# A change to a kernel

A Trainium2 kernel in Tile. Each change is traced through the code before it is run; then its result is given, and at the end why.

## The inputs

From the reference program:

~~~python
D_MODEL = 1024
BATCH = 1
SEQ = 1024
DEPTH = 1
CTX_LEN = 256
GRID_W = 64
N_MIXERS = 3
ALPHA = (2 * DEPTH) ** 0.25
BETA = (8 * DEPTH) ** -0.25
LN_EPS = 1e-6
RMS_EPS = 1e-6
N_MOD = 6
FFN_HIDDEN = -(-8 * D_MODEL // (3 * 256)) * 256
POOL_WINDOWS = (2, 4, 8, 16)
N_POOL_GROUPS = len(POOL_WINDOWS)
POOL_GROUP_DIM = D_MODEL // N_POOL_GROUPS
HGRN_HEAD_DIM = 128
HGRN_HEADS = D_MODEL // HGRN_HEAD_DIM
HGRN_CHUNK = 64
NA_HEAD_DIM = 64
NA_HEADS = D_MODEL // NA_HEAD_DIM
NA_ROWS = 8
NA_COLS = 16
NA_QBLOCK = 16
NA_KBAND = 32
N_POOL_LAYERS = len(range(0, DEPTH, N_MIXERS))
N_HGRN_LAYERS = len(range(1, DEPTH, N_MIXERS))
N_NA_LAYERS = len(range(2, DEPTH, N_MIXERS))
kernel_name = 'hybrid_pool_hgrn2_natten_dit_trunk'
_drawn_inputs = setup_inputs
def setup_inputs(seed: int = 0) -> dict:
    key = jax.random.key(seed)
    ks = jax.random.split(key, 20)
    D = D_MODEL
    F = FFN_HIDDEN
    GD = POOL_GROUP_DIM
    def nrm(k, shape, s):
        return jax.random.normal(k, shape, jnp.float32) * s
    return {
        'x': nrm(ks[0], (BATCH, SEQ, D), 1.0),
        'c': nrm(ks[1], (BATCH, D), 1.0),
        'ctx': nrm(ks[2], (BATCH, CTX_LEN, D), 1.0),
        'c_ctx': nrm(ks[3], (D,), 1.0),
        'mod_w': nrm(ks[4], (DEPTH, D, N_MOD * D), 0.5 * D ** -0.5),
        'mod_b': nrm(ks[5], (DEPTH, N_MOD * D), 0.02),
        'ln_g': 1.0 + nrm(ks[6], (DEPTH, 2, D), 0.02),
        'ln_b': nrm(ks[7], (DEPTH, 2, D), 0.02),
        'ffn_w_in': nrm(ks[8], (DEPTH, D, 2 * F), D ** -0.5),
        'ffn_w_out': nrm(ks[9], (DEPTH, F, D), BETA * F ** -0.5),
        'pool_w': nrm(ks[10], (N_POOL_LAYERS, N_POOL_GROUPS, GD, GD), BETA * GD ** -0.5),
        'pool_scale': 1.0 + nrm(ks[11], (N_POOL_LAYERS, D), 0.02),
        'hgrn_w_in': nrm(ks[12], (N_HGRN_LAYERS, D, 5 * D), D ** -0.5),
        'hgrn_lb_logits': 1.0 + nrm(ks[13], (2, DEPTH, D), 0.02),
        'hgrn_norm_w': 1.0 + nrm(ks[14], (N_HGRN_LAYERS, D), 0.02),
        'hgrn_w_out': nrm(ks[15], (N_HGRN_LAYERS, D, D), BETA * D ** -0.5),
        'na_w_qkv': nrm(ks[16], (N_NA_LAYERS, D, 3 * D), D ** -0.5),
        'na_rpb': nrm(ks[17], (N_NA_LAYERS, NA_HEADS, 2 * NA_ROWS - 1, 2 * NA_COLS - 1), 0.02),
        'na_w_out': nrm(ks[18], (N_NA_LAYERS, D, D), BETA * D ** -0.5),
    }
def setup_inputs(seed=0):
    import zlib
    import numpy as np
    out = dict(_drawn_inputs(seed))
    spreads = {}
    factors = {'mod_b': 4.471, 'pool_scale': 8.0}
    for name, (base, spread) in spreads.items():
        noise = np.random.default_rng([zlib.crc32(name.encode()), seed]).standard_normal(out[name].shape)
        drawn = base * np.exp(spread * noise) if base else spread * noise
        out[name] = __import__('jax').numpy.asarray(drawn.astype(out[name].dtype))
    for name, factor in factors.items():
        out[name] = (out[name] * factor).astype(out[name].dtype)
    return out
~~~

## The kernel

This version passes the check below. Lines that stand in the diff are not repeated here, as marked.

~~~python
from contextlib import ExitStack
import numpy as np
import concourse.bass as bass
import concourse.tile as tile
from concourse import mybir
from concourse._compat import with_exitstack
from concourse.masks import make_identity
F32 = mybir.dt.float32
F32R = mybir.dt.float32r
ACT = mybir.ActivationFunctionType
ALU = mybir.AluOpType
P = 128
D = 1024
T = 1024
F = 2816
KT = D // P
TT = T // P
NF = F // P
HALF = 512
# ... lines 20 to 31 stand in the diff
        m = np.zeros((T, T), np.float64)
        for i in t:
# ... lines 34 to 65 stand in the diff
        nc.tensor.matmul(ps, ll, rh, start=False, stop=last)
# ... lines 67 to 327 stand in the diff
    with tile.TileContext(nc) as tc:
        trunk_kernel(tc, *aps.values(), out)
    r = run_bass_kernel_spmd(nc, [{f"in_{k}": v for k, v in a.items()}], core_ids=[0])
    return r.results[0]["out_0"].reshape(1, T, D)
~~~

## The check

Each version is built for the chip and then run in the instruction-level simulator with its race detector on. The run must end, and the outputs must be finite and agree with the reference within bounds. A version can fail by a data race, a semaphore race, a deadlock, NaN or inf, wrong values, a read of memory that it has not written, or a refusal by the build. The simulator fills memory that was never written with NaN and refuses most reads of bytes that still belong to an earlier tile. Tile gives a tile its slot at its first write; tiles of one tag take their slots in the order in which the code first writes them, while other ready work may be reordered; a deadlock over slots is found when the kernel is built.

## Change 1, to the kernel above

~~~diff
--- before.py
+++ after.py
@@ -20,12 +20,16 @@
 ALPHA = 2.0**0.25
 LN_EPS = 1e-6
 WINDOWS = (2, 4, 8, 16)
-BAND = 144
+REACH = 8
+BAND = P + 2 * REACH
 SH1, SC1, G1, SH2, SC2, G2 = range(6)
-def pool_bands():
+ORDER = ((1, 2, 3, 4), (5, 6, 7, 0))
+N_CONST = 4 * BAND + 4 * 2 * REACH + 2 * 4
+def pool_constants():
     t = np.arange(T)
-    bands = np.zeros((P, 4, 3, BAND), np.float32)
-    sums = np.zeros((4, T), np.float32)
+    mid = np.zeros((P, 4, BAND), np.float32)
+    edge = np.zeros((P, 4, 2, REACH), np.float32)
+    sums = np.zeros((P, 2, 4), np.float32)
     for g, w in enumerate(WINDOWS):
         lo, hi = w // 2, w - 1 - w // 2
         start, end = np.clip(t - lo, 0, T), np.clip(t + hi + 1, 0, T)
@@ -34,32 +38,36 @@
             m[i, start[i] : end[i]] = 1.0 / (end[i] - start[i])
         m -= np.eye(T)
         m = m.astype(np.float32)
-        sums[g] = m.astype(np.float64).sum(1)
-        for kind, s in enumerate((0, 1, TT - 1)):
-            a, b = band_of(s)
-            bands[:, g, kind, : b - a] = m[a:b, s * P : (s + 1) * P].T
-    return bands, sums
-def band_of(s):
-    return max(0, s * P - 8), min(T, s * P + P + 8)
+        mid[:, g] = m[3 * P - REACH : 4 * P + REACH, 3 * P : 4 * P].T
+        edge[:, g, 0] = m[:REACH, :P].T
+        edge[:, g, 1] = m[T - REACH :, T - P :].T
+        s = m.astype(np.float64).sum(1)
+        sums[:, 0, g], sums[:, 1, g] = s[:P], s[T - P :]
+    return np.concatenate([q.reshape(P, -1) for q in (mid, edge, sums)], 1)
 @with_exitstack
 def trunk_kernel(ctx: ExitStack, tc: tile.TileContext, x, c, mod_w, mod_b, ln_g, ln_b, ffn_w_in, ffn_w_out,
-                 pool_w, pool_scale, bands, sums, out):
+                 pool_w, pool_scale, consts, out):
     nc = tc.nc
     keep = ctx.enter_context(tc.tile_pool(name="keep", bufs=1))
     ring = ctx.enter_context(tc.tile_pool(name="ring", bufs=1))
     psum = ctx.enter_context(tc.tile_pool(name="psum", bufs=4, space=bass.MemoryType.PSUM))
-    def kb4(tag, name, bufs, dt=F32, shape=(P, 1024)):
+    dram = ctx.enter_context(tc.tile_pool(name="dram", bufs=1, space=bass.MemoryType.DRAM))
+    def slot(tag, name, bufs, dt=F32, shape=(P, 1024)):
         return ring.tile(list(shape), dt, tag=tag, name=name, bufs=bufs)
     def stage(name, shape=(P, 1024)):
-        return kb4("stg", name, 4, F32, shape)
-    def row(name):
-        return kb4("row", name, 3)
-    def half_kb(name, dt=F32):
-        return ring.tile([P, HALF], dt, tag="tmp", name=name, bufs=4)
-    def bank_a(name):
-        return psum.tile([P, HALF], F32, tag="pa", name=name, bufs=4)
-    def bank_b(name):
-        return psum.tile([P, HALF], F32, tag="pb", name=name, bufs=4)
+        return slot("stg", name, 4, F32, shape)
+    def row(name, shape=(P, 1024)):
+        return slot("row", name, 3, F32, shape)
+    def half_row(name):
+        return slot("tmp", name, 4, F32, (P, HALF))
+    def wh_slot(name, dt=F32R, shape=(P, 4, 256)):
+        return slot("wh", name, 6, dt, shape)
+    def wl_slot(name, dt=F32R, shape=(P, 4, 256)):
+        return slot("wl", name, 6, dt, shape)
+    def bank(name, tag="pm"):
+        return psum.tile([P, HALF], F32, tag=tag, name=name, bufs=4)
+    def small(name, shape, bufs=1, tag=None):
+        return keep.tile(list(shape), F32, tag=tag or name, name=name, bufs=bufs)
     def mm3(ps, lh, ll, rh, rl, first, last):
         nc.tensor.matmul(ps, lh, rh, start=first, stop=False)
         nc.tensor.matmul(ps, lh, rl, start=False, stop=False)
@@ -67,261 +75,406 @@
     def split(hi, lo, src):
         nc.scalar.copy(hi, src)
         nc.vector.tensor_tensor(lo, src, hi.bitcast(F32), ALU.subtract)
-    rows = keep.tile([72, P], F32, tag="rows", name="rows")
+    rows = small("rows", (72, P))
     nc.sync.dma_start(rows[0:8, :], c[0].rearrange("(j p) -> j p", p=P))
     nc.sync.dma_start(rows[8:56, :], mod_b.rearrange("(j p) -> j p", p=P))
     nc.sync.dma_start(rows[56:64, :], ln_g[0].rearrange("(j p) -> j p", p=P))
     nc.sync.dma_start(rows[64:72, :], ln_b[0].rearrange("(j p) -> j p", p=P))
-    xr = keep.tile([P, TT, D], F32, tag="xr", name="xr")
-    xv = x.rearrange("(i p) d -> p i d", p=P)
-    band = [kb4("al", f"band{j}", 3, F32, (P, 2, 3, BAND)) for j in range(2)]
-    for j in range(2):
-        nc.sync.dma_start(band[j], bands[:, 2 * j : 2 * j + 2])
-    for i in range(0, TT, 2):
-        nc.sync.dma_start(xr[:, i : i + 2, :], xv[:, i : i + 2, :])
-    ident = keep.tile([P, P], F32, tag="ident", name="ident")
+    cst = small("consts", (P, N_CONST))
+    nc.sync.dma_start(cst, consts)
+    mid = cst[:, : 4 * BAND].rearrange("p (g t) -> p g t", g=4)
+    edge = cst[:, 4 * BAND : 4 * BAND + 8 * REACH].rearrange("p (g e t) -> p g e t", g=4, e=2)
+    row_sum = cst[:, 4 * BAND + 8 * REACH :].rearrange("p (e g) -> p e g", e=2)
+    xr = [slot(f"xr{i}", f"x{i}", 1) for i in range(TT)]
+    for i in range(TT):
+        nc.sync.dma_start(xr[i], x[i * P : (i + 1) * P, :])
+    def pool_w_raw(tiles):
+        for j, w in enumerate(tiles):
+            nc.sync.dma_start(w, pool_w[2 * j : 2 * j + 2].rearrange("g (k p) d -> p (g k) d", p=P))
+        return tiles
+    wp = pool_w_raw([wh_slot("wp0", F32), wl_slot("wp1", F32)])
+    ident = small("ident", (P, P))
     make_identity(nc, ident)
-    ones = keep.tile([P, P], F32, tag="ones", name="ones")
+    ones = small("ones", (P, P))
     nc.gpsimd.memset(ones, 1.0)
-    eps = keep.tile([P, 1], F32, tag="eps", name="eps")
+    eps = small("eps", (P, 1))
     nc.gpsimd.memset(eps, LN_EPS)
-    cols = keep.tile([P, 72], F32, tag="cols", name="cols")
-    ps = bank_b("ps_cols")
+    cols = small("cols", (P, 72))
+    ps = bank("ps_cols")
     nc.tensor.transpose(ps[:, :72], rows, ident[:72, :72])
     nc.vector.tensor_copy(cols, ps[:, :72])
-    s_col = keep.tile([P, KT], F32, tag="s_col", name="s_col")
+    s_col = small("s_col", (P, KT))
     nc.scalar.activation(s_col, cols[:, 0:8], ACT.Silu)
-    hh = keep.tile([P, KT, T], F32R, tag="hh", name="pt_hi")
-    hl = keep.tile([P, KT, T], F32R, tag="hl", name="pt_lo")
-    def pool_transposed(ct, half):
-        g = ct // 2
-        ps = bank_a(f"ps_pt{ct}_{half}")
-        h0, h1 = half * HALF, (half + 1) * HALF
-        todo = [s for s in range(TT) if band_of(s)[0] < h1 and band_of(s)[1] > h0]
-        for n, s in enumerate(todo):
-            a, b = band_of(s)
-            lo, hi = max(a, h0), min(b, h1)
-            kind = 0 if s == 0 else 2 if s == TT - 1 else 1
-            nc.tensor.matmul(ps[:, lo - h0 : hi - h0], xr[:, s, ct * P : (ct + 1) * P],
-                             band[g // 2][:, g % 2, kind, lo - a : hi - a],
-                             start=n == 0, stop=n == len(todo) - 1, skip_group_check=True)
-        hi_ = hh[:, ct, h0:h1]
-        nc.scalar.copy(hi_, ps)
-        nc.vector.tensor_tensor(hl[:, ct, h0:h1], ps, hi_.bitcast(F32), ALU.subtract)
+    def half_pair(half, name, dt=F32R, shape=(P, KT, HALF)):
+        return [slot(f"h{q}{half}", f"{name}_{q}{half}", 1, dt, shape) for q in "hl"]
+    def pool_spans(half):
+        spans = []
+        pieces = ((P, 0), ) if half == 0 else ((5 * P, 0), (0, 3 * P))
+        for t0, c0 in pieces:
+            t1 = t0 + (HALF if half == 0 else 3 * P if c0 == 0 else P)
+            for s in range(TT):
+                a, b = max(s * P - REACH, REACH), min(s * P + P + REACH, T - REACH)
+                lo, hi = max(a, t0), min(b, t1)
+                if lo < hi:
+                    o = lo - (s * P - REACH)
+                    spans.append((s, c0 + lo - t0, c0 + hi - t0, lambda g, o=o, n=hi - lo: mid[:, g, o : o + n]))
+            if t0 == 0:
+                spans.append((0, c0, c0 + REACH, lambda g: edge[:, g, 0, :]))
+            if t1 == T:
+                spans.append((TT - 1, c0 + t1 - t0 - REACH, c0 + t1 - t0, lambda g: edge[:, g, 1, :]))
+        return spans
+    pt = [half_pair(half, "pt") for half in range(2)]
+    def pool_transposed(half, ct):
+        ps = bank(f"ps_pt{half}_{ct}")
+        spans = pool_spans(half)
+        for n, (s, a, b, rhs) in enumerate(spans):
+            nc.tensor.matmul(ps[:, a:b], xr[s][:, ct * P : (ct + 1) * P], rhs(ct // 2),
+                             start=n == 0, stop=n == len(spans) - 1, skip_group_check=True)
+        hi = pt[half][0][:, ct, :]
+        nc.scalar.copy(hi, ps)
+        nc.vector.tensor_tensor(pt[half][1][:, ct, :], ps, hi.bitcast(F32), ALU.subtract)
     for half in range(2):
         for ct in range(KT):
-            pool_transposed(ct, half)
-    def mod_sum(j):
+            pool_transposed(half, ct)
+    def mod_w_tile(j, k):
+        w = stage(f"mw{j}_{k}")
+        nc.sync.dma_start(w, mod_w[k * P : (k + 1) * P, j * D : (j + 1) * D])
+        return w
+    def accumulate(acc, w, k, first):
+        if first:
+            nc.vector.tensor_scalar(acc, w, s_col[:, k : k + 1], None, ALU.mult)
+        else:
+            nc.vector.scalar_tensor_tensor(acc, w, s_col[:, k : k + 1], acc, ALU.mult, ALU.add)
+    def mod_col(j, on_pe=()):
         acc = row(f"acc{j}")
+        ps = bank(f"ps_col{j}")
+        started = False
         for k in range(KT):
-            w = stage(f"mw{j}_{k}")
-            nc.sync.dma_start(w, mod_w[k * P : (k + 1) * P, j * D : (j + 1) * D])
-            if k == 0:
-                nc.vector.tensor_scalar(acc, w, s_col[:, 0:1], None, ALU.mult)
-            else:
-                nc.vector.scalar_tensor_tensor(acc, w, s_col[:, k : k + 1], acc, ALU.mult, ALU.add)
-        return acc
-    def mod_col(j, plus):
-        acc = mod_sum(j)
-        ps = bank_b(f"ps_col{j}")
+            w = mod_w_tile(j, k)
+            if k not in on_pe:
+                accumulate(acc, w, k, k == 0)
+                continue
+            for n in range(KT):
+                nc.tensor.matmul(ps[:, n : n + 1], w[:, n * P : (n + 1) * P], s_col[:, k : k + 1],
+                                 start=not started, stop=False, skip_group_check=True)
+                started = True
         for n in range(KT):
-            nc.tensor.matmul(ps[:, n : n + 1], acc[:, n * P : (n + 1) * P], ones[:, 0:1], start=True, stop=True)
-        col = keep.tile([P, KT], F32, tag=f"col{j}", name=f"col{j}")
-        nc.vector.scalar_tensor_tensor(col, ps[:, :KT], plus, cols[:, 8 + j * KT : 8 + (j + 1) * KT], ALU.add, ALU.add)
-        return col
+            nc.tensor.matmul(ps[:, n : n + 1], acc[:, n * P : (n + 1) * P], ones[:, 0:1],
+                             start=not started, stop=n == KT - 1, skip_group_check=True)
+            started = True
+        return ps[:, :KT]
     def mod_row(j):
-        acc = mod_sum(j)
-        nc.vector.tensor_tensor(acc[0:1, :], acc[0:1, :], seed_row(j), ALU.add)
+        acc = row(f"acc{j}")
+        seed = stage(f"seed{j}", (1, D))
+        nc.sync.dma_start(seed, mod_b[j * D : (j + 1) * D].rearrange("(o d) -> o d", o=1))
+        for k in range(KT):
+            accumulate(acc, mod_w_tile(j, k), k, k == 0)
+        nc.vector.tensor_tensor(acc[0:1, :], acc[0:1, :], seed, ALU.add)
         banks = []
         for h in range(2):
-            ps = bank_b(f"ps_row{j}_{h}")
+            ps = bank(f"ps_row{j}_{h}")
             nc.tensor.matmul(ps, ones, acc[:, h * HALF : (h + 1) * HALF], start=True, stop=True)
             banks.append(ps)
         return banks
-    def seed_row(j):
-        b = kb4("ol", f"seedrow{j}", 3, F32, (1, 1024))
-        nc.sync.dma_start(b, mod_b[j * D : (j + 1) * D].rearrange("(o d) -> o d", o=1))
-        return b
-    wp = [kb4("ah", f"wp{j}", 3, F32, (P, 4, 256)) for j in range(2)]
-    for j in range(2):
-        nc.sync.dma_start(wp[j], pool_w[2 * j : 2 * j + 2].rearrange("g (k p) d -> p (g k) d", p=P))
+    def bias_col(j):
+        return cols[:, 8 + j * KT : 8 + (j + 1) * KT]
+    sc1 = small("sc1", (P, KT))
+    nc.vector.scalar_tensor_tensor(sc1, mod_col(SC1, (5, 6, 7)), 1.0, bias_col(SC1), ALU.add, ALU.add)
+    wps = [[slot(f"wp{q}{j}", f"wps{q}{j}", 1, F32R, (P, 4, 256)) for j in range(2)] for q in "hl"]
+    for n in range(KT):
+        j, k = n // 4, n % 4
+        hi = wps[0][j][:, k, :]
+        nc.scalar.activation(hi, wp[j][:, k, :], ACT.Copy, scale=sc1[:, n : n + 1])
+        nc.vector.scalar_tensor_tensor(wps[1][j][:, k, :], wp[j][:, k, :], sc1[:, n : n + 1], hi.bitcast(F32),
+                                       ALU.mult, ALU.subtract)
+    def pooled(half, p):
+        banks = []
+        for h in range(2):
+            ps = bank(f"ps_ox{half}_{p}_{h}")
+            for g in (2 * h, 2 * h + 1):
+                dst = ps[:, (g % 2) * 256 : (g % 2 + 1) * 256]
+                for k in range(2):
+                    lh, ll = (q[:, 2 * g + k, p * P : (p + 1) * P] for q in pt[half])
+                    rh, rl = (q[h][:, 2 * (g % 2) + k, :] for q in wps)
+                    mm3(dst, lh, ll, rh, rl, k == 0, k == 1)
+            banks.append(ps)
+        return banks
+    def column_half(h):
+        return slice(h * HALF, (h + 1) * HALF)
+    ox = []
+    for p in range(4):
+        o = (wh_slot, wl_slot)[p % 2](f"ox{p}", F32, (P, 1024))
+        for h, ps in enumerate(pooled(0, p)):
+            nc.scalar.copy(o[:, column_half(h)], ps)
+        ox.append(o)
     psc = row("psc")
     nc.sync.dma_start(psc, pool_scale.partition_broadcast(P))
-    sums_sb = kb4("ol", "sums_sb", 3, F32, (1, 4, 2, P))
-    nc.sync.dma_start(sums_sb, sums)
-    sc1 = mod_col(SC1, 1.0)
-    wph = [kb4("ah", "wph0", 3, F32R, (P, 4, 256)), kb4("al", "wph1", 3, F32R, (P, 4, 256))]
-    wpl = [kb4("oh", "wpl0", 3, F32R, (P, 4, 256)), kb4("oh", "wpl1", 3, F32R, (P, 4, 256))]
-    sh1 = mod_col(SH1, 0.0)
-    vrow = kb4("ol", "vrow", 3, F32, (1, 1024))
-    for g in range(4):
-        ps = bank_b(f"ps_v{g}")
-        for k in range(2):
-            nc.tensor.matmul(ps[:1, :256], sh1[:, 2 * g + k : 2 * g + k + 1], wp[g // 2][:, 2 * (g % 2) + k, :],
-                             start=k == 0, stop=k == 1)
-        nc.vector.tensor_copy(vrow[:, g * 256 : (g + 1) * 256], ps[:1, :256])
-    for j in range(2):
-        for n in range(4):
-            w = wp[j][:, n, :]
-            nc.vector.tensor_scalar(w, w, sc1[:, 4 * j + n : 4 * j + n + 1], None, ALU.mult)
-        split(wph[j], wpl[j], wp[j])
-    pooled = []
-    for i in range(TT):
-        o = kb4(("wl", "wl", "wl", "wh", "wh", "wh", "al", "al")[i], f"ox{i}", 3)
-        for h in range(2):
-            ps = bank_a(f"ps_ox{i}_{h}")
-            for gg in range(2):
-                g = 2 * h + gg
-                dst = ps[:, gg * 256 : (gg + 1) * 256]
-                edge = i in (0, TT - 1)
-                for k in range(2):
-                    lh, ll = (q[:, 2 * g + k, i * P : (i + 1) * P] for q in (hh, hl))
-                    n = 2 * (g % 2) + k
-                    rh, rl = wph[g // 2][:, n, :], wpl[g // 2][:, n, :]
-                    mm3(dst, lh, ll, rh, rl, k == 0, k == 1 and not edge)
-                if edge:
-                    nc.tensor.matmul(dst, sums_sb[:, g, 0 if i == 0 else 1, :], vrow[:, g * 256 : (g + 1) * 256],
-                                     start=False, stop=True)
-            nc.scalar.copy(o[:, h * HALF : (h + 1) * HALF], ps)
-        pooled.append(o)
-    g1 = row("g1")
+    g1 = slot("g1", "g1", 1)
     for h, ps in enumerate(mod_row(G1)):
-        s = slice(h * HALF, (h + 1) * HALF)
-        nc.vector.tensor_tensor(g1[:, s], ps, psc[:, s], ALU.mult)
-    def layer_norm_stats(z, name):
-        st = keep.tile([P, 2, 6], F32, tag="st", name=f"st{name}", bufs=3)
-        for h in range(2):
-            nc.vector.bn_stats(st[:, h, :], z[:, h * HALF : (h + 1) * HALF])
-        mv = keep.tile([P, 4], F32, tag="mv", name=f"mv{name}", bufs=3)
-        nc.vector.bn_aggr(mv[:, 0:2], st)
+        nc.vector.tensor_tensor(g1[:, column_half(h)], ps, psc[:, column_half(h)], ALU.mult)
+    def rstd_of(mv):
         nc.scalar.activation(mv[:, 2:3], mv[:, 1:2], ACT.Sqrt, bias=eps[:, 0:1])
         nc.vector.reciprocal(mv[:, 3:4], mv[:, 2:3])
         return mv[:, 0:1], mv[:, 3:4]
-    for i in range(TT):
-        o = pooled[i]
-        z = xr[:, i, :]
-        nc.gpsimd.tensor_tensor(o, o, g1, ALU.mult)
+    xn_of = {}
+    def first_norm(i):
+        z = xr[i]
+        st = small(f"st{i}", (P, 2, 6), 3, "st")
+        for h in range(2):
+            nc.vector.bn_stats(st[:, h, :], z[:, column_half(h)])
+        mv = small(f"mv{i}", (P, 4), 3, "mv")
+        nc.vector.bn_aggr(mv[:, 0:2], st)
+        mu, rstd = rstd_of(mv)
+        nc.vector.tensor_scalar(z, z, mu, rstd, ALU.subtract, ALU.mult)
+        xn_of[i] = dram.tile([P, D], F32, tag=f"xn{i}", name=f"xn{i}", bufs=1)
+    def keep_rows(half):
+        for i in ORDER[half]:
+            nc.sync.dma_start(xn_of[i], xr[i])
+    gain = small("gain", (P, KT))
+    shift = small("shift", (P, KT))
+    def mod2_piece(q, on_pe):
+        ps = bank(f"ps_m2_{q}")
+        for n, j in enumerate((SC2, SH2)):
+            at = j * D + q * 256
+            tiles = []
+            for kh in range(2):
+                w = stage(f"m2_{j}_{q}_{kh}", (P, 4, 256))
+                nc.sync.dma_start(w, mod_w[kh * HALF : (kh + 1) * HALF, at : at + 256].rearrange(
+                    "(k p) n -> p k n", p=P))
+                tiles.append(w)
+            first = n == 0
+            if on_pe:
+                for k in range(KT):
+                    for m in range(2):
+                        nc.tensor.matmul(ps[:, 2 * n + m : 2 * n + m + 1],
+                                         tiles[k // 4][:, k % 4, m * P : (m + 1) * P], s_col[:, k : k + 1],
+                                         start=first and k == 0 and m == 0, stop=n == 1 and k == KT - 1 and m == 1,
+                                         skip_group_check=True)
+            else:
+                acc = small(f"acc2_{j}_{q}", (P, 256), 2, "acc2")
+                for k in range(KT):
+                    accumulate(acc, tiles[k // 4][:, k % 4, :], k, k == 0)
+                for m in range(2):
+                    nc.tensor.matmul(ps[:, 2 * n + m : 2 * n + m + 1], acc[:, m * P : (m + 1) * P], ones[:, 0:1],
+                                     start=first and m == 0, stop=n == 1 and m == 1, skip_group_check=True)
+        k2 = slice(2 * q, 2 * q + 2)
+        sc, sh = small(f"sc2_{q}", (P, 2), 2, "sc2"), shift[:, k2]
+        nc.vector.scalar_tensor_tensor(sc, ps[:, 0:2], 1.0, bias_col(SC2)[:, k2], ALU.add, ALU.add)
+        nc.vector.tensor_tensor(gain[:, k2], sc, cols[:, 56:64][:, k2], ALU.mult)
+        nc.vector.tensor_tensor(sh, sc, cols[:, 64:72][:, k2], ALU.mult)
+        nc.vector.tensor_tensor(sh, sh, ps[:, 2:4], ALU.add)
+        nc.vector.tensor_tensor(sh, sh, bias_col(SH2)[:, k2], ALU.add)
+    hT = [None, None]
+    def to_hidden_in(half, k):
+        ps = bank(f"ps_h{half}_{k}")
+        for n, i in enumerate(ORDER[half]):
+            nc.tensor.transpose(ps[:, n * P : (n + 1) * P], xr[i][:, k * P : (k + 1) * P], ident)
+        h32 = half_row(f"h32_{half}_{k}")
+        hi, lo = (q[:, k, :] for q in hT[half])
+        nc.scalar.activation(hi, ps, ACT.Identity, bias=shift[:, k : k + 1], scale=gain[:, k : k + 1])
+        nc.vector.tensor_scalar(h32, ps, gain[:, k : k + 1], shift[:, k : k + 1], ALU.mult, ALU.add)
+        nc.vector.tensor_tensor(lo, h32, hi.bitcast(F32), ALU.subtract)
+    def w_in(pair, kh):
+        tiles = []
+        for part in range(2):
+            at = part * F + pair * 256
+            w = stage(f"wi{pair}_{kh}_{part}", (P, 4, 256))
+            nc.sync.dma_start(w, ffn_w_in[kh * HALF : (kh + 1) * HALF, at : at + 256].rearrange(
+                "(k p) n -> p k n", p=P))
+            hi, lo = wh_slot(f"wih{pair}_{kh}_{part}"), wl_slot(f"wil{pair}_{kh}_{part}")
+            split(hi, lo, w)
+            tiles.append((hi, lo))
+        return tiles
+    a_of = {}
+    class Job:
+        def __init__(self, pair, half):
+            self.pair, self.half = pair, half
+            self.banks = {(part, m): bank(f"ps_u{pair}_{half}_{part}_{m}", "pj") for m in range(2) for part in range(2)}
+        def step(self, k, tiles):
+            rh, rl = (q[:, k, :] for q in hT[self.half])
+            for (part, m), ps in self.banks.items():
+                lh, ll = (q[:, k % 4, m * P : (m + 1) * P] for q in tiles[part])
+                mm3(ps, lh, ll, rh, rl, k == 0, k == KT - 1)
+        def finish(self):
+            for m in range(2):
+                f = 2 * self.pair + m
+                a = half_row(f"a{f}_{self.half}")
+                nc.scalar.activation(a, self.banks[0, m], ACT.Silu)
+                nc.vector.tensor_tensor(a, a, self.banks[1, m], ALU.mult)
+                d = dram.tile([P, HALF], F32, tag=f"a{f}_{self.half}", name=f"ad{f}_{self.half}", bufs=1)
+                nc.sync.dma_start(d, a)
+                a_of[f, self.half] = d
+    def whole_job(pair, half, w):
+        job = Job(pair, half)
+        for k in range(KT):
+            job.step(k, w[k // 4])
+        job.finish()
+    for p, i in enumerate(ORDER[0]):
+        o, z = ox[p], xr[i]
+        nc.vector.tensor_tensor(o, o, g1, ALU.mult)
         nc.vector.scalar_tensor_tensor(z, z, ALPHA, o, ALU.mult, ALU.add)
-        mu, rstd = layer_norm_stats(z, f"a{i}")
-        nc.vector.tensor_scalar(z, z, mu, rstd, ALU.subtract, ALU.mult)
-    sc2 = mod_col(SC2, 1.0)
-    sh2 = mod_col(SH2, 0.0)
-    gain = keep.tile([P, KT], F32, tag="gain", name="gain")
-    shift = keep.tile([P, KT], F32, tag="shift", name="shift")
-    nc.vector.tensor_tensor(gain, sc2, cols[:, 56:64], ALU.mult)
-    nc.vector.tensor_tensor(shift, sc2, cols[:, 64:72], ALU.mult)
-    nc.vector.tensor_tensor(shift, shift, sh2, ALU.add)
-    hh = keep.tile([P, KT, T], F32R, tag="hh", name="h_hi")
-    hl = keep.tile([P, KT, T], F32R, tag="hl", name="h_lo")
+        first_norm(i)
+    mod2_piece(0, True)
+    hT[0] = half_pair(0, "h")
+    w0 = [w_in(0, 0)]
+    job = Job(0, 0)
+    for q in range(4):
+        if q + 1 < 4:
+            mod2_piece(q + 1, False)
+        if q == 1:
+            w0.append(w_in(0, 1))
+        for k in (2 * q, 2 * q + 1):
+            to_hidden_in(0, k)
+        for k in (2 * q, 2 * q + 1):
+            job.step(k, w0[k // 4])
+    job.finish()
+    w1 = [w_in(1, kh) for kh in range(2)]
+    whole_job(1, 0, w1)
+    def second_half_rows(p, bent):
+        i = ORDER[1][p]
+        z = xr[i]
+        for h, ps in enumerate(pooled(1, p)):
+            o, s = half_row(f"o{i}_{h}"), column_half(h)
+            if bent is None:
+                nc.vector.tensor_tensor(o, ps, g1[:, s], ALU.mult)
+            else:
+                for g in range(2):
+                    s2 = slice(g * 256, (g + 1) * 256)
+                    nc.vector.scalar_tensor_tensor(o[:, s2], bent[:, h * HALF + g * 256 : h * HALF + (g + 1) * 256],
+                                                   row_sum[:, 1 if i else 0, 2 * h + g : 2 * h + g + 1], ps[:, s2],
+                                                   ALU.mult, ALU.add)
+                nc.vector.tensor_tensor(o, o, g1[:, s], ALU.mult)
+            nc.vector.scalar_tensor_tensor(z[:, s], z[:, s], ALPHA, o, ALU.mult, ALU.add)
+        first_norm(i)
+    for p in range(2):
+        second_half_rows(p, None)
+    sh1 = small("sh1", (P, KT))
+    nc.vector.tensor_tensor(sh1, mod_col(SH1), bias_col(SH1), ALU.add)
+    wp = pool_w_raw([stage(f"wpr{j}", (P, 4, 256)) for j in range(2)])
+    acc = row("acc_v")
+    for n in range(KT):
+        dst = acc[:, (n // 2) * 256 : (n // 2 + 1) * 256]
+        if n % 2 == 0:
+            nc.vector.tensor_scalar(dst, wp[n // 4][:, n % 4, :], sh1[:, n : n + 1], None, ALU.mult)
+        else:
+            nc.vector.scalar_tensor_tensor(dst, wp[n // 4][:, n % 4, :], sh1[:, n : n + 1], dst, ALU.mult, ALU.add)
+    bent = row("bent")
+    for h in range(2):
+        ps = bank(f"ps_v{h}")
+        nc.tensor.matmul(ps, ones, acc[:, column_half(h)], start=True, stop=True)
+        nc.scalar.copy(bent[:, column_half(h)], ps)
+    for p in range(2, 4):
+        second_half_rows(p, bent)
+    hT[1] = half_pair(1, "h")
+    for k in range(KT):
+        to_hidden_in(1, k)
+    whole_job(1, 1, w1)
     for half in range(2):
-        for k in range(KT):
-            ps = bank_b(f"ps_h{half}_{k}")
-            for n in range(4):
-                nc.tensor.transpose(ps[:, n * P : (n + 1) * P], xr[:, 4 * half + n, k * P : (k + 1) * P], ident)
-            h32 = half_kb(f"h32_{half}_{k}")
-            s = slice(half * HALF, (half + 1) * HALF)
-            nc.scalar.activation(h32, ps, ACT.Identity, bias=shift[:, k : k + 1], scale=gain[:, k : k + 1])
-            split(hh[:, k, s], hl[:, k, s], h32)
-    def ln_row(name, src):
-        r = row(name)
+        keep_rows(half)
+    whole_job(0, 1, [w_in(0, kh) for kh in range(2)])
+    for pair in range(2, NF // 2):
+        w = [w_in(pair, kh) for kh in range(2)]
+        for half in range(2):
+            whole_job(pair, half, w)
+    PLACES = [("xr0", "xr1"), ("xr2", "xr3"), ("xr4", "xr5"), ("xr6", "xr7"), ("wph0", "wpl0"), ("wph1", "wpl1"),
+              "h0", "h0", "h0", "h0", "h1", "h1", "h1", "h1",
+              ("xr0", "xr1"), ("xr2", "xr3"), ("xr4", "xr5"), ("xr6", "xr7"), ("wph0", "wpl0"), ("wph1", "wpl1"),
+              "h0", "h0"]
+    RELOADED = ["h1", "h1", "h1", "h1", ("xr0", "xr1"), ("xr2", "xr3"), ("xr4", "xr5"), ("xr6", "xr7"),
+                ("wph0", "wpl0"), ("wph1", "wpl1")]
+    block = {}
+    def w_out(f, place, again=""):
+        w = stage(f"wo{f}{again}")
+        nc.sync.dma_start(w, ffn_w_out[f * P : (f + 1) * P, :])
+        if isinstance(place, str):
+            at, tiles = block.get(place, (4, None))
+            if at == 4:
+                at, tiles = 0, half_pair(int(place[1]), f"wo{f}{again}", F32R, (P, 4, 1024))
+            block[place] = (at + 1, tiles)
+            hi, lo = (q[:, at, :] for q in tiles)
+        else:
+            hi, lo = (slot(tag, f"wo{f}{again}_{tag}", 1, F32R) for tag in place)
+        split(hi, lo, w)
+        return hi, lo
+    def hidden(f, half):
+        src = half_row(f"ar{f}_{half}")
+        nc.sync.dma_start(src, a_of[f, half])
+        a = wl_slot(f"as{f}_{half}", F32R, (P, 2, HALF))
+        split(a[:, 0, :], a[:, 1, :], src)
+        return a
+    def out_steps(banks, f_list, a, w, first, last):
+        for b, ps in enumerate(banks):
+            t, s = slice((b // 2) * P, (b // 2 + 1) * P), column_half(b % 2)
+            for f in f_list:
+                hi, lo = w[f]
+                mm3(ps, a[f][:, 0, t], a[f][:, 1, t], hi[:, s], lo[:, s], first and f == f_list[0],
+                    last and f == f_list[-1])
+            if last:
+                yield b, ps
+    def bring_row(name, src):
+        r = wh_slot(name, F32, (P, 1024))
         nc.sync.dma_start(r, src.partition_broadcast(P))
         return r
-    def w_in_half(f, part):
-        w = stage(f"wi{f}_{part}", (P, KT, P))
-        at = part * F + f * P
-        nc.sync.dma_start(w, ffn_w_in[:, at : at + P].rearrange("(k p) n -> p k n", p=P))
-        wh = kb4("wh", f"wih{f}_{part}", 3, F32R, (P, KT, P))
-        wl = kb4("wl", f"wil{f}_{part}", 3, F32R, (P, KT, P))
-        split(wh, wl, w)
-        return wh, wl
-    w_next = [w_in_half(0, 0), w_in_half(0, 1)]
-    acc = mod_row(G2)
-    g2 = row("g2")
-    for h, ps in enumerate(acc):
-        nc.vector.tensor_copy(g2[:, h * HALF : (h + 1) * HALF], ps)
-    lg, lb = ln_row("ln1g", ln_g[0]), ln_row("ln1b", ln_b[0])
-    def residual(i):
-        z = xr[:, i, :]
-        nc.vector.scalar_tensor_tensor(z, z, ALPHA, lg, ALU.mult, ALU.mult)
-        nc.vector.scalar_tensor_tensor(z, lb, ALPHA, z, ALU.mult, ALU.add)
-    def hidden(f, ws):
-        gate, up = [], []
-        for banks, (wh, wl) in ((gate, ws[0]), (up, ws[1])):
-            for half in range(2):
-                ps = bank_a(f"ps_u{f}_{len(gate)}_{len(up)}")
-                s = slice(half * HALF, (half + 1) * HALF)
-                for k in range(KT):
-                    mm3(ps, wh[:, k, :], wl[:, k, :], hh[:, k, s], hl[:, k, s], k == 0, k == KT - 1)
-                banks.append(ps)
-        ah = kb4("ah", f"ah{f}", 3, F32R)
-        al = kb4("al", f"al{f}", 3, F32R)
-        for half in range(2):
-            s = slice(half * HALF, (half + 1) * HALF)
-            sg = half_kb(f"sg{f}_{half}")
-            nc.scalar.activation(sg, gate[half], ACT.Silu)
-            nc.vector.tensor_tensor(sg, sg, up[half], ALU.mult)
-            split(ah[:, s], al[:, s], sg)
-        return ah, al
-    def w_out_rows(f):
-        w = stage(f"wo{f}")
-        nc.sync.dma_start(w, ffn_w_out[f * P : (f + 1) * P, :])
-        nc.vector.tensor_tensor(w, w, g2, ALU.mult)
-        oh = kb4("oh", f"oh{f}", 3, F32R)
-        ol = kb4("ol", f"ol{f}", 3, F32R)
-        split(oh, ol, w)
-        return oh, ol
-    def out_tile(i, group, emit):
-        for h in range(2):
-            ps = bank_b(f"ps_y{i}_{h}_{len(group)}")
-            s = slice(h * HALF, (h + 1) * HALF)
-            t = slice(i * P, (i + 1) * P)
-            for n, ((ah, al), (oh, ol)) in enumerate(group):
-                mm3(ps, ah[:, t], al[:, t], oh[:, s], ol[:, s], n == 0, n == len(group) - 1)
-            emit(i, s, ps)
-    def add_into(i, s, ps):
-        nc.vector.tensor_tensor(xr[:, i, s], xr[:, i, s], ps, ALU.add)
-    groups = [(2 * j, 2 * j + 1) for j in range(NF // 2)]
-    a_of, w_of = {}, {}
-    norm2 = None
-    done = 0
-    for f in range(NF):
-        ws = w_next
-        if f + 1 < NF:
-            w_next = [w_in_half(f + 1, 0), w_in_half(f + 1, 1)]
-        a_of[f] = hidden(f, ws)
-        w_of[f] = w_out_rows(f)
-        if f == 0:
-            for i in range(TT):
-                residual(i)
-        ready = f == NF - 1
-        while done < len(groups) and (groups[done][1] < f or ready):
-            if done == len(groups) - 1:
-                break
-            group = [(a_of.pop(n), w_of.pop(n)) for n in groups[done]]
-            for i in range(TT):
-                out_tile(i, group, add_into)
-            done += 1
-    group = [(a_of.pop(n), w_of.pop(n)) for n in groups[-1]]
-    lg, lb = ln_row("ln2g", ln_g[1]), ln_row("ln2b", ln_b[1])
-    for i in range(TT):
-        out_tile(i, group, add_into)
-        z = xr[:, i, :]
-        mu, rstd = layer_norm_stats(z, f"b{i}")
-        nc.vector.tensor_scalar(z, z, mu, rstd, ALU.subtract, ALU.mult)
-        nc.vector.tensor_tensor(z, z, lg, ALU.mult)
-        nc.vector.tensor_tensor(z, z, lb, ALU.add)
-        nc.sync.dma_start(out[i * P : (i + 1) * P, :], z)
+    w_of = {}
+    g2 = lg1 = lb1 = lg2 = lb2 = None
+    def residual(half):
+        res = []
+        for p, i in enumerate(ORDER[half]):
+            z = row(f"res{i}") if p else slot("g1", f"res{i}", 1)
+            nc.sync.dma_start(z, xn_of[i])
+            nc.vector.scalar_tensor_tensor(z, z, ALPHA, lg1, ALU.mult, ALU.mult)
+            nc.vector.scalar_tensor_tensor(z, lb1, ALPHA, z, ALU.mult, ALU.add)
+            res.append(z)
+        return res
+    for half in range(2):
+        order = list(range(NF)) if half == 0 else list(range(10, NF)) + list(range(10))
+        head, tail = 2, 5 if half else 4
+        cuts = [order[:head]] + [[f] for f in order[head : NF - tail]] + [order[NF - tail :]]
+        banks = [bank(f"ps_y{half}_{b}", "pj" if b < 4 else "pm") for b in range(8)]
+        a = {}
+        res = None
+        for n, f_list in enumerate(cuts):
+            for f in f_list:
+                if half == 0:
+                    w_of[f] = w_out(f, PLACES[f])
+                elif f < 10:
+                    w_of[f] = w_out(f, RELOADED[f], "r")
+                a[f] = hidden(f, half)
+            if half == 0 and n == 6:
+                acc = mod_row(G2)
+                g2 = wh_slot("g2", F32, (P, 1024))
+                for h, ps in enumerate(acc):
+                    nc.vector.tensor_copy(g2[:, column_half(h)], ps)
+                lg1, lb1 = bring_row("lg1", ln_g[0]), bring_row("lb1", ln_b[0])
+                lg2, lb2 = bring_row("lg2", ln_g[1]), bring_row("lb2", ln_b[1])
+            if n == len(cuts) - 4:
+                res = residual(half)
+            for b, ps in out_steps(banks, f_list, a, w_of, n == 0, n == len(cuts) - 1):
+                p, h = b // 2, b % 2
+                i, z, s = ORDER[half][p], res[p], column_half(h)
+                y = half_row(f"y{i}_{h}")
+                nc.vector.tensor_tensor(y, ps, g2[:, s], ALU.mult)
+                nc.vector.tensor_tensor(z[:, s], z[:, s], y, ALU.add)
+                if h == 0:
+                    st = small(f"su{i}", (P, 2, 6), 3, "st")
+                nc.vector.bn_stats(st[:, h, :], z[:, s])
+                if h == 1:
+                    mv = small(f"mw{i}", (P, 4), 3, "mv")
+                    nc.vector.bn_aggr(mv[:, 0:2], st)
+                    mu, rstd = rstd_of(mv)
+                    for s in (column_half(0), column_half(1)):
+                        nc.vector.scalar_tensor_tensor(z[:, s], z[:, s], mu, lg2[:, s], ALU.subtract, ALU.mult)
+                        nc.vector.scalar_tensor_tensor(z[:, s], z[:, s], rstd, lb2[:, s], ALU.mult, ALU.add)
+                        nc.sync.dma_start(out[i * P : (i + 1) * P, s], z[:, s])
 def kernel(**inputs):
     import concourse.bacc as bacc
     from concourse.bass_utils import run_bass_kernel_spmd
     nc = bacc.Bacc("TRN2", target_bir_lowering=False, num_devices=1)
-    bands, sums = pool_bands()
     a = {k: np.ascontiguousarray(inputs[k]) for k in
          ("x", "c", "mod_w", "mod_b", "ln_g", "ln_b", "ffn_w_in", "ffn_w_out", "pool_w", "pool_scale")}
     for k in ("x", "mod_w", "mod_b", "ln_g", "ln_b", "ffn_w_in", "ffn_w_out", "pool_w", "pool_scale"):
         a[k] = a[k][0]
-    a["bands"] = bands
-    a["sums"] = np.ascontiguousarray(np.stack([sums[:, :P], sums[:, T - P :]], 1)[None])
+    a["consts"] = pool_constants()
     aps = {k: nc.dram_tensor(f"in_{k}", v.shape, mybir.dt.from_np(v.dtype), kind="ExternalInput").ap()
            for k, v in a.items()}
     out = nc.dram_tensor("out_0", (T, D), F32, kind="ExternalOutput").ap()
~~~

### Trace

1. The diff, in order.
 - Constants: `BAND` = 128 + 16 = 144, plus `REACH`, `ORDER` and `N_CONST` = 576 + 64 + 8 = 648. `pool_constants` packs mid, edge and sums.
 - Pools: a DRAM pool is added. Ring tags are `stg` 4, `row` 3, `tmp` 4, `wh` 6, `wl` 6, with singles `xr0`..`xr7`, `hh0/hl0/hh1/hl1`, `wph*/wpl*`, `g1`. PSUM has `pm` 4 and `pj` 4.
 - Pooling: `pool_spans` and `pool_transposed`, now per half, into `pt`.
 - Modulation: `mod_col` partly on TensorE, `mod_row`, `mod2_piece`.
 - First part: first-half rows, `Job`, second-half rows with `bent`, `w1` held across both halves.
 - Hidden activations and normalized rows go through DRAM.
 - Second part: `w_out` into reused slots, eight `ps_y` banks per half, residual and norm at the end.
 - Host: one `consts` input.

2. Space, since it looks tight. Ring bytes per partition: `xr*` 8 × 4096 = 32768; `h*` 4 × 16384 = 65536; `wp*` 16384; `stg` 16384; `row` 12288; `tmp` 8192; `wh` and `wl` 24576 each; `g1` 4096. The sum is 204800. Keep: rows 512, consts 2592, ident and ones 1024, cols 288, five columns of 32 = 160, eps 32, st 3 × 64, mv 3 × 32, acc2 2048, sc2 2 × 32, together 7008. The total is 211808. The Trainium skill's SBUF page gives about 208 KiB usable, about 212,800 bytes, so about 1,000 bytes remain. It fits on the printed tiles. PSUM takes 4 + 4 banks, exactly the eight that the chip has.

3. Pooling spans. For half 0, s = 0 gives a = 8, b = 136, o = 16 - 0 = 8 - (-8), so mid columns 16..143. For s = 3: a = 376, hi = 512. For s = 4: a = 504, hi = 512, o = 0. The edge span covers columns 128..135 of `ORDER`'s token 0..7 only in half 1, where `t0 == 0` is the second piece with c0 = 0. Half 0 runs from t0 = 128 to 640, so its first spans are s = 0 (128..136, o = 136) and its last is s = 5 (632..640). This corrects the numbers just given, which took t0 as 0: `pieces = ((P, 0), )` starts at 128, matching `ORDER[0]` = tiles 1..4.

4. Half 1: piece (640, c0 = 0), t1 = 640 + `P` if c0 is not 0, else `3 * P`, so 640..1024 in columns 0..383; piece (0, 384) is 0..128. That matches tiles 5, 6, 7, 0. The end edge lands at 376..383 with s = 7, the start edge at 384..391 with s = 0. Is any column left out? Mid stops at 1016 and starts at 8, and the edges fill the rest. One `start` at n = 0 clears the bank's bits; later disjoint columns overwrite and overlapping ones add, as the skill's PSUM page states. This closes.

5. `mod_col(SC1, (5, 6, 7))`: k = 0..4 go to `acc`, k = 5 is the first matmul with start True, and the `acc` sums add to set bits. `mod2_piece` likewise starts once per bank: columns 0..1 for SC2, 2..3 for SH2. No second clear occurs.

6. Reuse of SBUF slots. `hT[0] = half_pair(0, "h")` follows the last `pooled(0, p)`, and `hT[1]` follows `pooled(1, 3)`. `w_out` takes `xr0` only after `keep_rows`. `wh` peaks at 4 in `w_in`, since `w1` has four and no other `wh` tile is written until `whole_job(1, 1, w1)`. In the second part, `g2, lg1, lb1, lg2, lb2` make 5 of 6. `wl` holds at most the tail of 5 `hidden` tiles. `row` holds three `res` rows, with the fourth in `g1`. In `stg`, the seed plus a weight makes 2. f = 20, 21 open a new `h0` block after f = 6..9 are used by n = 8. None of these tags holds a tile that waits on later code.

7. PSUM tag `pm` in the first part. `pooled` takes 2, `mod_row(G1)` 2, `to_hidden_in` 1, `mod2_piece` 1; each is read before the next demand needs a fifth. `Job` takes four of `pj` and `finish` reads them. No tile is left open over four or more later ones of its tag.

8. PSUM in the second part. `banks = [bank(f"ps_y{half}_{b}", "pj" if b < 4 else "pm") for b in range(8)]` gives `ps_y0_4`..`ps_y0_7` the tag `pm`. Half 0: head 2, tail 4, so `cuts` has 1 + 16 + 1 = 18 entries. At n = 0, f_list = [0, 1], `out_steps` runs through all eight banks with `first` True: each bank gets 2 × 3 matmuls. It yields only when `last`, yet the loop over `b` still runs every matmul. After n = 0 all four `pm` slots belong to `ps_y0_4..7`. They accumulate at n = 1..17 and are read at n = 17 by `nc.vector.tensor_tensor(y, ps, g2[:, s], ALU.mult)`.

9. Does anything ask for `pm` in between? At `if half == 0 and n == 6:` comes `acc = mod_row(G2)`. In it, `ps = bank(f"ps_row{j}_{h}")` uses the default `tag="pm"`, twice, and `nc.tensor.matmul(ps, ones, acc[...], start=True, stop=True)` is the first write. That is a fifth and a sixth `pm` tile while four are open.

10. Could the scheduler place `ps_row5_0` ahead of `ps_y0_4`? Tiles of one tag are first written in code order, and `ps_y0_4..7` are written at n = 0, before n = 6. Could one of the four be released sooner? Their last readers are the `y` products at n = 17. Those read `g2`, which is written by `nc.vector.tensor_copy(g2[:, column_half(h)], ps)` from the `ps_row5_*` banks. So `ps_row5_0` waits for a release of `ps_y0_4..7`, that release waits for `y`, `y` waits for `g2`, and `g2` waits for `ps_row5_0`. The circle is closed. The `pj` slots are no help: they are another tag and equally full with `ps_y0_0..3`.

11. Remaining places, briefly. `residual(0)` at n = 14 follows the row brought in at n = 6. The second half never calls `mod_row`. Engine placement is legal for what is printed: GpSimd only does memsets, and PSUM is read by VectorE and ScalarE, one PSUM tensor per VectorE instruction. For `ACT.Copy` with a column scale the skill names per-partition scale operands as allowed.

12. Weighing. The space margin is thin but positive, and the PSUM accumulation marks close. The slot circle on `pm` depends on no timing: every schedule that keeps code order within the tag meets it. The build should stop with a deadlock over slots before any value is computed.

Verdict before the run: it deadlocks (chance of passing: 4 in 100).

### Result

The version deadlocked.

~~~text
DeadlockException: Deadlock detected!
Tile res5_5130 (needed by I-5131, InstDMACopy from kernel.py::424) is waiting for a slot of tag 'g1' of pool 'ring' (bufs=1); all of that tag's slots are held by res1_4373.
Tile res4_4385 (needed by I-4386, InstDMACopy from kernel.py::424) is waiting for a slot of tag 'row' of pool 'ring' (bufs=3); all of that tag's slots are held by acc5_4060, res2_4377, res3_4381.
Tile wo0r_h1_5055 (needed by I-5057, InstTensorCopy from kernel.py::76) is waiting for a slot of tag 'hh1' of pool 'ring' (bufs=1); all of that tag's slots are held by wo10_h1_4195.
Tile ps_row5_0_4088 (needed by I-4089, InstMatmult from kernel.py::176) is waiting for a slot of tag 'pm' of pool 'psum' (bufs=4); all of that tag's slots are held by ps_y0_4_3802, ps_y0_5_3803, ps_y0_6_3804, ps_y0_7_3805.
Tile wo4r_5203 (needed by I-5204, InstDMACopy from kernel.py::388) is waiting for a slot of tag 'stg' of pool 'ring' (bufs=4); all of that tag's slots are held by wo0r_5053, wo1r_5088, wo2r_5121, wo3r_5170.
If the tiles on a line above must be live at the same time, raise bufs= for their tag or give some of them another tag.
  line 481, in kernel: with tile.TileContext(nc) as tc:
~~~

## Trying a fix

Steps 8 to 10 found this: `ps_row5_0` waits on `pm`, whose four slots hold `ps_y0_4` to `ps_y0_7`. The `res`, `hh1` and `stg` lines wait behind that circle. The repair must write `g2` before `out_steps` first writes those banks; `n == 0` does so with every tag kept.

~~~diff
--- before.py
+++ after.py
@@ -441,5 +441,5 @@
                     w_of[f] = w_out(f, RELOADED[f], "r")
                 a[f] = hidden(f, half)
-            if half == 0 and n == 6:
+            if half == 0 and n == 0:
                 acc = mod_row(G2)
                 g2 = wh_slot("g2", F32, (P, 1024))
~~~

At `n == 0` both `ps_row5` banks are first written and copied into `g2` before any `ps_y0` bank, so `pm` turns over. The five rows take 5 of 6 `wh` slots, after the last `w_in`; `stg` holds a seed and passing weights. `acc5` frees its `row` slot, leaving three for `res2`, `res3`, `res4`. Reloaded weights follow their predecessors' last uses. The risk left is values, not yet tested. Chance of passing: 85 in 100.

The patched version passed the check.

The run confirms that the circle over `pm` is gone, that the values agree and that the tiles fit; the patched version was not run on a chip. It cures the fault by moving the `mod_row(G2)` block from `n == 6` to `n == 0`, still inside the loop but ahead of the first `out_steps`. "must write `g2` before" is too strong: sums copied out unscaled, given free slots for the copies, would also free the banks. "before any `ps_y0` bank" is too strong as well: the tag's order puts the first writes of the `ps_row5` banks before those of `ps_y0_4` to `ps_y0_7`, but for the `pj` banks it is code order only. No printed place needs the same mending.

## Why change 1 failed

The deciding rule: a slot frees only after its tile's last access, and, as the check's text says, the tiles of one tag are first written in code order. Before the change, `w_out_rows` multiplied the weights by `g2`, computed ahead of the loop over `f`, and each `ps_y` bank was read by `add_into` within its own `out_tile`. No output bank stayed open over a `mod_row` call.

On a chip. The build stops while the instructions are being ordered, so no program exists and nothing reaches a chip.

The trace in hindsight. Steps 8 to 10 decided it, and they hold.

Step 3 is false in "The edge span covers columns 128..135": for half 1 the start edge is `(0, c0, c0 + REACH, ...)` with c0 = 384, so columns 384..391, as step 4 says. Step 3's first numbers assumed t0 = 0, and it corrected them itself to t0 = 128.

Step 6's closing sentence, "None of these tags holds a tile that waits on later code", is too strong for `row`: in the failing version the last readers of `acc5` are the `ps_row5` matmuls, which wait for a slot that the reads at n = 17 would free. In the patched version those matmuls come before the output banks in code order, so `acc5` frees its slot.

Step 11's "GpSimd only does memsets" rests partly on `make_identity`, whose body is not printed.

The byte sums of step 2 recount to 204800 and 7008, total 211808. The 18 cuts of step 8 also recount. The patched version passed with one line changed, so the run showed no second fault behind the first.

To carry over. When a change keeps accumulators open in every slot of a PSUM tag across a loop, look for any call inside that loop that takes a bank of the same tag, and check whether the accumulators' remaining matmuls or their readers need that call's result, directly or through other tiles and slots.
